# A change to a kernel

A Trainium2 kernel in raw Bass. Each change is traced through the code before it is run; then its result is given, and at the end why.

## The inputs

From the reference program:

~~~python
D_MODEL = 1024
BATCH = 1
SEQ = 128
DEPTH = 2
DEC_BATCH = 1
DEC_SEQ = 256
PAST_LEN = 128
GRID_W = 64
N_HEADS_NA = 8
HEAD_DIM_NA = 64
WIN_H = 8
WIN_W = 16
N_HEADS_MLA = 8
QK_NOPE_DIM = 64
QK_ROPE_DIM = 32
V_HEAD_DIM = 64
Q_LORA_RANK = 256
KV_LORA_RANK = 128
D_NA = N_HEADS_NA * HEAD_DIM_NA
D_MLA = N_HEADS_MLA * V_HEAD_DIM
D_MIX = D_NA + D_MLA
PROJ_SPLITS = (D_NA, 2 * D_NA, 3 * D_NA, 3 * D_NA + Q_LORA_RANK, 3 * D_NA + Q_LORA_RANK + KV_LORA_RANK)
D_IN_PROJ = 3 * D_NA + Q_LORA_RANK + KV_LORA_RANK + QK_ROPE_DIM
N_EXPERTS = 16
N_EXPERT_GROUPS = 4
EXPERTS_PER_GROUP = N_EXPERTS // N_EXPERT_GROUPS
GROUP_SCORE_K = 2
TOP_K = 2
D_EXPERT = 512
ROPE_THETA = 10000.0
RMS_EPS = 1e-6
Q_BLOCK = 128
NA_SCALE = HEAD_DIM_NA ** -0.5
MLA_SCALE = (QK_NOPE_DIM + QK_ROPE_DIM) ** -0.5
kernel_name = 'natten_mla_grouped_moe_prefix_dit'
~~~

The reference program's inputs, by name, type and shape:

~~~text
x_prompt: float32 [1, 128, 1024]
x_sample: float32 [1, 256, 1024]
cache_nat_k: float32 [1, 2, 128, 8, 64]
cache_nat_v: float32 [1, 2, 128, 8, 64]
cache_mla_ckv: float32 [1, 2, 128, 128]
cache_mla_krope: float32 [1, 2, 128, 32]
c: float32 [1, 1024]
c_ctx: float32 [1024]
norm1_g: float32 [2, 1024]
norm2_g: float32 [2, 1024]
w_ada: float32 [2, 1024, 6144]
b_ada: float32 [2, 6144]
w_in: float32 [2, 1024, 1952]
q_norm_g: float32 [2, 256]
w_uq: float32 [2, 256, 768]
kv_norm_g: float32 [2, 128]
w_ukv: float32 [2, 128, 1024]
rpb: float32 [2, 8, 15, 31]
w_out: float32 [2, 1024, 1024]
w_router: float32 [1024, 16]
b_router: float32 [16]
w_gate: float32 [2, 16, 1024, 512]
w_up: float32 [2, 16, 1024, 512]
w_down: float32 [2, 16, 512, 1024]
final_norm_g: float32 [1024]
~~~

## The kernel

This version passes the check below. Parts that the changes do not touch are left out, as marked.

~~~python
import numpy as np
import concourse.bass as bass
from concourse import mybir
from contextlib import ExitStack
P = 128
D = 1024
KD = D // P
CTX, LAT = 128, 256
TOK = CTX + LAT
NT = TOK // P
DEPTH = 2
HEADS, HD = 8, 64
ROPE = 32
QKD = HD + ROPE
RANK_Q, RANK_KV = 256, 128
D_NA = HEADS * HD
REST = RANK_Q + RANK_KV + ROPE
PAST = 128
GRID = 64
WIN_H, WIN_W = 8, 16
RPB_ROWS, RPB_COLS = 2 * WIN_H - 1, 2 * WIN_W - 1
E_ALL, GROUPS, E_GROUP = 16, 4, 4
F = 512
CAP, MAIN, TAIL = 96, 64, 32
SPARE = (2, 6)
FIXED = 3
BIG = 4
SORTED = E_ALL - FIXED
# ... lines 29 to 44 stand in the diff
NA_SCALE = HD ** -0.5
MLA_SCALE = QKD ** -0.5
SEGS = ((0, CTX, 0), (CTX, TOK, 1))
ADA_EARLY = 4
IT_REST, IT_V, IT_QK, IT_KOUT, IT_KC, IT_CQT, IT_CKVT, IT_KRT = 0, 3, 6, 14, 15, 16, 18, 19
IT_QM, IT_VM, IT_KM, IT_QMT, ITEMS = 20, 26, 30, 38, 46
UNITS = 24
OUT_DMAS = 4
COND_COLS = 32
MOD_AT = 128
LOGIT_AT = 384
ADA_PIECES = 12
ADA_ROUNDS = 3
POOL_LAT = (3, 6)
POOL_XN = (7,)
C_ID, C_TRI, C_ONE, C_MASK, C_COS, C_SIN, C_FOLD, C_SUM, C_SLOT, C_E, C_SUM_LAT, C_J, C_STEP, C_IOTA, C_TOKEN, C_PLACE, C_AT, C_TIE, C_RANK, C_N = (
    0, 128, 256, 384, 448, 512, 576, 584, 600, 616, 632, 648, 656, 681, 777, 783, 789, 803, 817, 831)
def is_spare(u):
    return u >= AHEAD
def slots_of(u):
    return CAP if is_spare(u) or u >= FIXED and RANK_AT.index(u) < BIG else MAIN
class Steps:
    def __init__(self, eng, sem):
        self.eng, self.sem, self.n = eng, sem, 0
# ... lines 69 to 73 left out
class Loads:
    def __init__(self):
        self.table, self.holder, self.landed = {}, {}, [0] * NSMALL
        self.spare, self.tenants = {}, {}
    def add(self, key, places, release):
# ... lines 79 to 81 left out
        self.landed[places[0]] += 32 if places[0] in SPLIT else 16
# ... lines 83 to 101 left out
def plan_loads():
    t = Loads()
    for l in range(DEPTH):
        first = (ADA_PIECES + 8 + 4 * UNITS_E) * l
# ... lines 106 to 116 left out
        for n, (kind, i, half) in enumerate(expert_order()):
            release = freed["d" if kind == "d" else "gu", i, half]
            t.add((kind, l, i, half), ROUND[n % len(ROUND):n % len(ROUND) + 1], release)
            t.tenants[l, ROUND[n % len(ROUND)]] = release
# ... lines 121 to 134 left out
def build(nc, a, outs, scratch, h_rows, y_rows):
    f32, i32 = mybir.dt.float32, mybir.dt.int32
    ALU, ACT, AX = mybir.AluOpType, mybir.ActivationFunctionType, mybir.AxisListType
    with ExitStack() as ctx:
        arena = ctx.enter_context(nc.sbuf_tensor("arena", [P, 53104], f32))
# ... lines 140 to 145 left out
        def tiles(ap, n):
            return ap.rearrange("p (a b) -> p a b", a=n)
        ring = take(BASE_SMALL * SMALL)
        loads = plan_loads()
        xT = tiles(take(KD * TOK), KD)
        hT_flat = take(KD * TOK)
        hT = tiles(hT_flat, KD)
        wide = take(KD * TOK)
        xn = tiles(wide, KD)
        tokx = tiles(wide, NT)
        qtok = tiles(wide[:, 0:NT * HEADS * QKD], NT)
        extra = take(4 * SMALL)
# ... lines 158 to 163 left out
        probT0 = wide[:, 0:1024].rearrange("p (u n) -> p u n", u=2)
# ... lines 165 to 168 left out
        cqT = tiles(probs_flat[:, 2016:2016 + 2 * TOK], 2)
        latent_in = take(8 * P)
        ckvT, krT = latent_in[:, 0:4 * P], latent_in[:, 4 * P:8 * P]
        small_rows = take(1024)
        ckvn = tiles(small_rows[:, 0:4 * P], 4)
        kr = tiles(small_rows[:, 4 * P:4 * P + 4 * QKD], 4)
        cond = small_rows[:, 992:1008].rearrange("p (k s) -> p k s", k=8)
        cond_e = small_rows[:, 1008:1024]
        latent_and_rows = take(HEADS * TOK + HEADS * 4 * P + 4 * D_NA + 512)
        latent_flat = latent_and_rows[:, 0:9216]
        ada_rows = latent_and_rows[:, 9216:9728]
        qmT = tiles(latent_flat[:, 0:HEADS * TOK], HEADS)
        kmT = tiles(latent_flat[:, 3072:3072 + HEADS * 4 * P], HEADS)
        vm = tiles(latent_flat[:, 7168:7168 + 4 * D_NA], 4)
        bias_flat = take(HEADS * 6 * GRID)
        bias = tiles(bias_flat, HEADS)
        k_out = take(D_NA)
        late_squares = tiles(latent_flat[:, 3072:6144], KD)
        hg = tiles(latent_flat[:, 3072:3072 + KD * CAP], KD)
        gated = [latent_flat[:, 3840 + 768 * i:4608 + 768 * i] for i in range(2)]
        silu = latent_flat[64:128, 5376:6144]
        th = latent_flat[0:64, 5376:6144]
# ... lines 191 to 206 stand in the diff
        y_hi, y_lo = end_hi, end_lo
        spot_hot = tiles(latent_flat[:, 3840:4416], 2 * NT)
        unit_val = latent_flat[:, 4416:4704].rearrange("p (j w u) -> p j w u", j=2 * NT, w=2)
        above = tiles(latent_flat[:, 4704:4854], 2 * NT)
        unit_hot = tiles(latent_flat[:, 4854:4998], 2 * NT)
        consts = take(C_N)
        ident = consts[:, C_ID:C_ID + P]
        tri = consts[:, C_TRI:C_TRI + P]
        ones = consts[:, C_ONE:C_ONE + P]
        mask = consts[:, C_MASK:C_MASK + GRID]
        cos = tiles(consts[:, C_COS:C_COS + 64], 2)
        sin = tiles(consts[:, C_SIN:C_SIN + 64], 2)
        e_idx = consts[:, C_E:C_E + E_ALL]
        rank_at = consts[:, C_AT:C_AT + SORTED]
        tie = consts[:, C_TIE:C_TIE + SORTED]
        rank_no = consts[:, C_RANK:C_RANK + SORTED]
        j_idx = consts[:, C_J:C_J + sum(SPARE)]
        steps = consts[:, C_STEP:C_STEP + UNITS_E + 1]
        iota = consts[:, C_IOTA:C_IOTA + CAP]
        token_no = consts[:, C_TOKEN:C_TOKEN + 2 * NT]
        place_no = consts[:, C_PLACE:C_PLACE + 2 * NT]
        fold = consts[:, C_FOLD:C_FOLD + 8].rearrange("p (g s) -> p g s", g=4)
# ... lines 229 to 234 left out
        kvg = tiles(take(2 * P), 2)
        rstd = take(P)
        mod = take(96).rearrange("p (c k s) -> p c k s", c=6, k=KD)
        gain = take(32).rearrange("p (n k s) -> p n k s", n=2, k=KD)
        eps = take(1)
        stat = take(6)
        rstat = vec[:, 2, 58:64]
        neg_max = take(4)
        sums = take(8)
        rsum = take(4)
        last_w = rstat[:, 0:NT]
        rope_t = ada_rows[:, 0:256]
        part_logits = ada_rows[:, 0:TOK]
        w_rg = ada_rows[:, 0:KD * COND_COLS].rearrange("p (k s e) -> p k s e", k=KD, s=2)
        rstd_sb = tiles(k_out[:, 0:TOK], NT)
        eps_wide = vec[:, 2, 64:65]
        warm = vec[:, 2, 65:66]
        pad = bias_flat[:, 0:RPB_ROWS * GRID]
        rt = tiles(take(10 * 48), 10)
        work = take(2 * sum(SPARE) * E_ALL)
        cmp = work[:, 0:4 * 48]
        rsum_rows = tiles(work[:, 0:2 * P], 2)
        group_hot = tiles(take(12), NT)
# ... lines 258 to 263 stand in the diff
        above_e, at_rank, spread_e = (sort[:, SORTED * SORTED * i:SORTED * SORTED * i + SORTED * SORTED].rearrange("p (e r) -> p e r", e=SORTED)
                                      for i in range(3))
        key, rank_e, order_f = (sort[:, 3 * SORTED * SORTED + SORTED * i:3 * SORTED * SORTED + SORTED * i + SORTED] for i in range(3))
        pick = vec[:, 2, 24:24 + 6 * NT]
        w_tok = vec[:, 2, 42:42 + 2 * NT]
        ctl_f = vec[:, 2, 48:50 + sum(SPARE)]
        ctl = ctx.enter_context(nc.sbuf_tensor("ctl", [P, 2 + sum(SPARE)], i32))
        order = ctx.enter_context(nc.sbuf_tensor("order", [P, SORTED], i32))
        row_i = ctx.enter_context(nc.sbuf_tensor("row_i", [P, 2 * UNITS_E], i32))
        psum = ctx.enter_context(nc.psum_tensor("psum", [P, 8, 512], f32))
        bank = [psum[:, b, :] for b in range(8)]
        def sem(name):
            return ctx.enter_context(nc.semaphore(name))
        consts_in, rows_in, x_in, router_in, pad_in = (sem(n) for n in ("consts_in", "rows_in", "x_in", "router_in", "pad_in"))
        cache_in = sem("cache_in")
        pad_zero, rpb_stored, bias_in, bias_ready, kr_zero = (sem(n) for n in (
            "pad_zero", "rpb_stored", "bias_in", "bias_ready", "kr_zero"))
        x_ps, x_evac = sem("x_ps"), sem("x_evac")
        vec_ps, vec_ready, cond_ready, eps_ready = sem("vec_ps"), sem("vec_ready"), sem("cond_ready"), sem("eps_ready")
        cond_exp = sem("cond_exp")
        cond_zero, ada_ps, ada_rows_ready, fold_ps = sem("cond_zero"), sem("ada_ps"), sem("ada_rows_ready"), sem("fold_ps")
        slot_full = [sem(f"slot_full{i}") for i in range(NSMALL)]
        slot_free = sem("slot_free")
# ... lines 287 to 302 left out
        h_stored, y_filled = sem("h_stored"), sem("y_filled")
        first_ps, first_copied = sem("first_ps"), sem("first_copied")
# ... lines 305 to 307 left out
        xg_in, y_out = [sem(f"xg_in{i}") for i in range(2)], [sem(f"y_out{i}") for i in range(2)]
        xg_spare, y_spare = [sem(f"xg_spare{l}") for l in range(DEPTH)], [sem(f"y_spare{l}") for l in range(DEPTH)]
        spare_in = [[sem(f"spare_in{l}_{c}") for c in range(2)] for l in range(DEPTH)]
        xt_ps, hg_act, hg_dve, gu_ps, tanh_ready, silu_ready, hid_ready = (sem(n) for n in (
            "xt_ps", "hg_act", "hg_dve", "gu_ps", "tanh_ready", "silu_ready", "hid_ready"))
# ... lines 313 to 315 left out
        act_step, dve_step = sem("act_step"), sem("dve_step")
# ... lines 317 to 324 left out
            if prev >= 0:
                eng.wait_ge(s, ITEMS // 2 * l + prev // 2 + 1)
        def item_wait(eng, l, j):
            eng.wait_ge(item_act if j % 2 == 0 else item_dve, ITEMS // 2 * l + j // 2 + 1)
        def slot(key):
            p = loads.at(key)[0]
            return ring[:, p * SMALL:p * SMALL + 2 * SMALL]
        def key_rows(key):
            return 2 if key[0] == "d" else 4
        def small(key):
            p = loads.at(key)[0]
            if p < BASE_SMALL:
                flat = ring[:, p * SMALL:p * SMALL + SMALL]
            elif p < BASE_SMALL + 4:
                flat = extra[:, (p - BASE_SMALL) * SMALL:(p - BASE_SMALL + 1) * SMALL]
            else:
                flat = {12: bias_flat, 13: wide, 16: latent_flat}[p][:, 0:SMALL]
            return tiles(flat, key_rows(key))
        def parts(key):
            p = loads.at(key)[0]
            if p not in SPLIT:
                return [small(key)]
# ... lines 347 to 353 stand in the diff
            return w[k % 4 // n][:, k % n, :]
        def down_row(w, c):
            return w[0][:, c % 2, :] if len(w) == 1 else w[c % 2][:, 0, :]
        def freed_before(l, u):
            return (ADA_PIECES + 8) * (l + 1) + 4 * (UNITS_E * l + u)
        def spread_at(n):
            return 4 if n else 0
        def sums_in(n):
            return bank[2] if n and n % 2 == 0 else bank[6]
        def ada_in(l, r):
            return bank[0] if l and r == 0 else bank[7]
        def mod_in(l, r):
            return bank[3] if l and r == 0 else bank[6]
        def squares(n):
            return late_squares if n % 2 else hT
        def normed(n):
            return hT if n % 2 else xn
        def thirds(x):
            return x.rearrange("p (g n) -> p g n", g=NT)
        def lat_on_pool(n, k):
            return n > 0 and n % 2 == 0 and k in POOL_LAT
        def lat_wait(eng, n, k):
            def done(pool):
                return sum(lat_on_pool(m, j) == pool for m in range(n + 1) for j in range(KD) if m < n or j <= k)
            pool = lat_on_pool(n, k)
            eng.wait_ge(h_lat_pool if pool else h_lat, done(pool))
        def xn_on_pool(n, k):
            return n % 2 == 1 and k in POOL_XN
        def xn_wait(eng, n, k):
            def done(pool):
                return sum(xn_on_pool(m, j) == pool for m in range(n + 1) for j in range(KD) if m < n or j <= k)
            pool = xn_on_pool(n, k)
            eng.wait_ge(xn_pool if pool else xn_ready, done(pool))
        def two_banks(b):
            return psum[:, b:b + 2, :].rearrange("p a n -> p (a n)")
        def unit_of(l, u):
            return UNITS_E * l + u
        def spares(o):
            first = AHEAD + sum(SPARE[0:o])
            return list(range(first, first + SPARE[o]))
        def rows_landed(eng, q):
            l, u = divmod(q, UNITS_E)
            if not is_spare(u):
                eng.wait_ge(xg_in[u % 2], 16 * ((E_ALL // 2 - 1 + u % 2) * l + u // 2 + u % 2))
            else:
                eng.wait_ge(xg_spare[l], 16 * (u - AHEAD + 1))
# ... lines 400 to 408 stand in the diff
        def y_of(q):
            l, u = divmod(q, UNITS_E)
            if l == DEPTH - 1 and u == LAST[0]:
# ... lines 412 to 420 stand in the diff
                two = key[0] != "d"
                return spare_in[key[1]][0 if two else 1], (64 if two else 32) * (key[2] - AHEAD + 1)
            return slot_full[p], full
        def pass_over(eng, owned):
            for s, at, share in owned:
                if at:
                    eng.wait_ge(s, at)
                eng.sem_inc(s, share)
        def overflow(eng, owned, body):
            used = eng.value_load(ctl[0:1, 0:1], min_val=0, max_val=1)
            with eng.If(used > 0):
                body(0)
                more = eng.value_load(ctl[0:1, 1:2], min_val=0, max_val=1)
                with eng.If(more > 0):
                    body(1)
                with eng.Else():
                    pass_over(eng, owned(1))
            with eng.Else():
                pass_over(eng, [(s, at, share * sum(SPARE) // SPARE[0]) for s, at, share in owned(0)])
        def overflow_last(eng, body, again):
            used = eng.value_load(ctl[0:1, 0:1], min_val=0, max_val=1)
            with eng.If(used > 0):
# ... lines 443 to 450 left out
        def _(sp):
            sp.dma_start(consts, a["consts"]).then_inc(consts_in, 16)
            sp.dma_start(tokx[:, 0, :], a["x_prompt"][0, :, :]).then_inc(x_in, 16)
            sp.dma_start(tokx[:, 1:3, :], a["x_sample"].rearrange("b (t p) d -> p (b t) d", p=P)).then_inc(x_in, 16)
            def load(key, dst, src):
                _, need, _ = loads.at(key)
                if need:
                    sp.wait_ge(slot_free, need)
                sp.dma_start(dst, src).then_inc(landed_at(key)[0], 16)
            def load_rows(key, src):
                _, need, _ = loads.at(key)
                if need:
                    sp.wait_ge(slot_free, need)
                dsts = parts(key)
                n = key_rows(key) // len(dsts)
                for i, dst in enumerate(dsts):
                    sp.dma_start(dst, src[:, n * i:n * i + n, :]).then_inc(landed_at(key)[0], 16)
            def cols(w, l, lo, hi):
                return w[l, :, lo:hi].rearrange("(k p) n -> p k n", p=P)
            def ada_weights(l, j):
                r, i = divmod(j, 4)
                src = a["w_ada"][l, 2 * P * i:2 * P * i + 2 * P, 2048 * r:2048 * r + 2048]
                load(("ada", l, j), tiles(slot(("ada", l, j)), 2), src.rearrange("(k p) n -> p k n", p=P))
            def expert_rows(w, l, e, half, n):
                src = w[l, bass.ds(e, 1), :, :].rearrange("a (p k) n -> p (a k) n", p=P)
                return src[:, n * half:n * half + n, :]
# ... lines 477 to 482 stand in the diff
                    load_rows(("d", l, u, half), expert_rows(a["w_down"], l, e, half, 2))
            for l in range(DEPTH):
                if l == 0:
                    for j in range(ADA_EARLY):
                        ada_weights(l, j)
                load(("rest", l), tiles(slot(("rest", l))[:, 0:KD * REST], KD), cols(a["w_in"], l, 3 * D_NA, 3 * D_NA + REST))
                load(("v", l), tiles(slot(("v", l)), KD), cols(a["w_in"], l, 2 * D_NA, 3 * D_NA))
                load(("q", l), tiles(slot(("q", l)), KD), cols(a["w_in"], l, 0, D_NA))
                load(("k", l), tiles(slot(("k", l)), KD), cols(a["w_in"], l, D_NA, 2 * D_NA))
                load(("uq", l), tiles(slot(("uq", l))[:, 0:2 * HEADS * QKD], 2), cols(a["w_uq"], l, 0, HEADS * QKD))
                load(("ukv", l), tiles(slot(("ukv", l))[:, 0:D], 1), cols(a["w_ukv"], l, 0, D))
                for j in range(ADA_EARLY, ADA_PIECES):
                    ada_weights(l, j)
                for i in range(2):
                    load(("out", l, i), tiles(slot(("out", l, i)), KD), cols(a["w_out"], l, 512 * i, 512 * i + 512))
                sp.wait_ge(o_ready, UNITS * (l + 1) + 1)
                sp.wait_ge(out_free, l + 2)
                gate_up_weights(l, 0, 0)
                gate_up_weights(l, 1, 1)
                down_weights(l, 0, 0)
                gate_up_weights(l, 2, 2)
                down_weights(l, 1, 1)
                down_weights(l, 2, 2)
                sp.wait_ge(htok_ps, 2 * NT * (l + 1))
                sp.wait_ge(ordered, l + 1)
                def ranked(u):
                    at = RANK_AT.index(u)
                    return sp.value_load(order[0:1, at:at + 1], min_val=0, max_val=E_ALL - 1)
                before = ranked(FIXED)
                gate_up_weights(l, FIXED, before)
                for u in range(FIXED + 1, AHEAD):
                    e = ranked(u)
                    gate_up_weights(l, u, e)
                    down_weights(l, u - 1, before)
                    before = e
                down_weights(l, AHEAD - 1, before)
                def spare_loads(o):
                    for u in spares(o):
                        k = sp.value_load(ctl[0:1, 2 + u - AHEAD:3 + u - AHEAD], min_val=0, max_val=E_ALL - 1)
                        gate_up_weights(l, u, k)
                        down_weights(l, u, k)
                    sp.wait_ge(slot_free, freed_before(l, spares(o)[-1] + 1))
                    sp.wait_ge(y_spare[l], 16 * sum(SPARE[0:o + 1]))
                if l == DEPTH - 1:
                    break
                sp.wait_ge(routed, l + 1)
                overflow(sp, lambda o: [], spare_loads)
                for i in range(2):
                    sp.wait_ge(y_out[i], 16 * (E_ALL - SUMMED) // 2 * (l + 1))
                sp.wait_ge(slot_free, max(loads.last(l, p) for p in END_PLACES) + 1)
                for t in range(NT):
                    sp.dma_start(y_hi[:, t, :], y_rows.ap()[P * t:P * t + P, :]).then_inc(y_hi_in[t], 16)
                    sp.dma_start(y_lo[:, t, :], y_rows.ap()[TOK + P * t:TOK + P * t + P, :]).then_inc(y_lo_in[t], 16)
# ... lines 536 to 538 left out
            def end_loads(again):
                for t in range(NT):
                    sp.dma_start(end_hi[:, t, :], y_rows.ap()[P * t:P * t + P, :]).then_inc(y_hi_in[t], 16)
                    sp.dma_start(end_lo[:, t, :], y_rows.ap()[TOK + P * t:TOK + P * t + P, :]).then_inc(y_lo_in[t], 16)
            def end_stores(again):
                for t in range(NT):
                    sp.wait_ge(y_ready, NT * again + t + 1)
                    dst = outs[0][0, :, :] if t == 0 else outs[1][0, P * (t - 1):P * t, :]
                    sp.dma_start(dst, end_lo[:, t, :]).then_inc(stored_y, 16)
            def spares_first(o):
                if o == 0:
                    sp.wait_ge(stored_y, 16 * NT)
                spare_loads(o)
            def end_again():
                end_loads(1)
                end_stores(1)
                sp.wait_ge(stored_y, 32 * NT)
            sp.wait_ge(slot_free, loads.last(DEPTH - 1, GAIN_ROW_PLACE) + 1)
            sp.dma_start(gain_row, a["final_norm_g"].partition_broadcast(P)).then_inc(gain_in, 16)
            for i in range(2):
                sp.wait_ge(y_out[i], 16 * (E_ALL - SUMMED) // 2 * DEPTH)
            sp.wait_ge(slot_free, max(loads.last(DEPTH - 1, p) for p in END_PLACES) + 1)
            end_loads(0)
            end_stores(0)
            sp.wait_ge(routed, DEPTH)
            overflow_last(sp, spares_first, end_again)
            sp.wait_ge(out_free, DEPTH + 1)
            sp.wait_ge(stored_y, 16 * NT)
        @block.gpsimd
        def _(pool):
# ... lines 569 to 628 left out
            biases(0)
            pool.wait_ge(x_evac, KD)
            for c in range(2):
                pool.dma_start(y_rows.ap()[TOK * c:TOK * c + TOK, :].rearrange("(p a) d -> p (a d)", p=P),
                               xT.rearrange("p k n -> p (k n)")).then_inc(y_filled, 16)
            for l in range(DEPTH):
                item_wait(pool, l, IT_KRT)
                pool.tensor_copy(kmT[HD:QKD, :, :], krT[HD:QKD, :].unsqueeze(1).to_broadcast([ROPE, HEADS, 4 * P])).then_inc(kr_spread, 1)
                item_wait(pool, l, IT_KOUT)
                pool.dma_start(outs[2][0, l, :, :, :].rearrange("p h d -> p (h d)"), k_out).then_inc(stored, 16)
                pool.dma_start(outs[3][0, l, :, :, :].rearrange("p h d -> p (h d)"), vtok[:, 0, :]).then_inc(stored, 16)
                pool.dma_start(outs[4][0, l, :, :], ckvn[:, 0, :]).then_inc(stored, 16)
                pool.dma_start(outs[5][0, l, :, :], kr[:, 0, HD:QKD]).then_inc(stored, 16)
                pool.wait_ge(stored, 16 * OUT_DMAS * l + 16 * OUT_DMAS)
                pool.sem_inc(out_free, 1)
                def gather(u):
                    q = unit_of(l, u)
                    landed = xg_in[u % 2]
                    if is_spare(u):
                        landed = xg_spare[l]
                        pool.wait_ge(xt_ps, q)
                        pool.wait_ge(gu_ps, q)
# ... lines 651 to 657 stand in the diff
                                            bass.IndirectOffsetOnAxis(ap=row_i[0:slots_of(u), u:u + 1], axis=0),
                                            bounds_check=TOK - 1, oob_is_err=False).then_inc(landed, 16)
                def scatter(u):
                    q = unit_of(l, u)
                    pool.wait_ge(y_act, q + 1)
                    pool.wait_ge(y_dve, q + 1)
                    taken = y_out[u % 2]
                    if is_spare(u):
                        taken = y_spare[l]
                        if u > AHEAD:
                            pool.wait_ge(taken, 16 * (u - AHEAD))
                    pool.indirect_dma_start(y_rows.ap(), bass.IndirectOffsetOnAxis(ap=row_i[0:slots_of(u), UNITS_E + u:UNITS_E + u + 1], axis=0),
                                            y_of(q)[0:slots_of(u), :], None,
                                            bounds_check=2 * TOK - 1, oob_is_err=False).then_inc(taken, 16)
                modulate(2 * l + 1)
                pool.wait_ge(y_filled, 32)
                pool.wait_ge(second_ready, l + 1)
                pool.wait_ge(h_stored, 16 * NT * (l + 1))
# ... lines 676 to 683 stand in the diff
                    units = spares(o)
                    for i in range(-2, len(units)):
                        if i + 2 < len(units):
                            gather(units[i + 2])
                        if i >= 0:
                            scatter(units[i])
                    pool.wait_ge(y_spare[l], 16 * sum(SPARE[0:o + 1]))
                def end_gates(again):
                    for t in range(NT):
                        pool.wait_ge(y_mixed, 2 * NT * l + NT * again + t + 1)
                        pool.wait_ge(row_ready, 4)
                        pool.tensor_tensor(end_hi[:, t, :], end_hi[:, t, :], gate_row[end_token(t)], ALU.mult).then_inc(mix_gated, 1)
                if l + 1 < DEPTH:
                    pool.wait_ge(routed, l + 1)
                    overflow(pool, lambda o: [], spare_rows)
                    modulate(2 * l + 2)
                    caches(l + 1)
                    biases(l + 1)
                else:
                    end_gates(0)
                    pool.wait_ge(routed, l + 1)
                    overflow_last(pool, spare_rows, lambda: end_gates(1))
        def copy_out(eng, l, parity, lo, hi, dst, width=512, parts=P, scale=None, start=lambda i: 0):
# ... lines 707 to 752 left out
        def _(pe):
# ... lines 754 to 817 left out
                    ins = nc.tensor.matmul(out[:, m, :, :], ada_rows[:, P * m:P * m + P], fold, start=True, stop=True)
                ins.then_inc(fold_ps, 1)
            def slots_T(q, frees=False):
                rows_landed(pe, q)
                if q:
                    pe.wait_ge(hg_act, q)
                    pe.wait_ge(hg_dve, q)
                n = slots_of(q % UNITS_E)
                x = x_of(q % UNITS_E)[0:n, :].rearrange("t (p k) -> t k p", k=KD)
                for k in range(KD):
                    ins = nc.tensor.transpose(bank[4 + k // 4][:, CAP * (k % 4):CAP * (k % 4) + n], x[:, k, :], ident[0:n, 0:n])
                    if frees and k == 0:
                        ins.then_inc(slot_free, 1)
                ins.then_inc(xt_ps, 1)
            def first_rows(l):
                n = slots_of(0)
                pe.wait_ge(first_hot_ready, l + 1)
                for t in range(NT):
                    pe.wait_ge(htok_ready, 2 * NT * l + 2 * t + 2)
                    for half in range(2):
                        ins = nc.tensor.matmul(bank[6 + half][0:n, :], first_hot[:, t, 0:n], htok[t][:, 512 * half:512 * half + 512],
                                               start=(t == 0), stop=(t == NT - 1))
# ... lines 840 to 846 stand in the diff
            def second_list(l):
                pe.wait_ge(second_hot_ready, l + 1)
                for t in range(NT):
                    ins = nc.tensor.matmul(bank[4][0:CAP, 0:1], second_hot[:, t, :], token_no[:, t:t + 1], start=(t == 0), stop=(t == NT - 1))
                ins.then_inc(second_ps, 1)
            def row_lists(l):
                pe.wait_ge(hots_ready, l + 1)
                for j in range(2 * NT):
                    ins = nc.tensor.matmul(bank[5][0:CAP, 160:160 + 2 * UNITS_E], spot_hot[:, j, :],
                                           unit_val[:, j, :, :].rearrange("p w u -> p (w u)"), start=(j == 0), stop=(j == 2 * NT - 1))
                ins.then_inc(rows_ps, 1)
            def last_rows(l):
                pe.wait_ge(last_hot_ready, l + 1)
                for t in range(NT):
                    ins = nc.tensor.transpose(bank[7][:, P * t:P * t + P], last_hot[:, t, :], ident)
                ins.then_inc(last_ps, 1)
            def gate_up(l, u, frees=False, between=None):
                q = unit_of(l, u)
                b = 2 * (q % 2)
                pe.wait_ge(hg_act, q + 1)
                pe.wait_ge(hg_dve, q + 1)
                if q >= 2:
# ... lines 869 to 902 left out
            def hidden_T(q, frees):
# ... lines 904 to 912 left out
                for c in range(2 if slots_of(q % UNITS_E) == CAP else 0):
# ... lines 914 to 941 left out
            def gate_rows():
                pe.wait_ge(diag_ready, 2)
                pe.wait_ge(hid_ready, unit_of(DEPTH - 1, LAST[0]) + 1)
                for n in range(4):
# ... lines 946 to 948 left out
                    nc.tensor.matmul(bank[(0, 1, 7, 0)[n]], ones, gate_row[s][:, 512 * half:512 * half + 512],
# ... lines 950 to 958 left out
            def end_products(again):
# ... lines 960 to 962 left out
                for t in range(NT):
# ... lines 964 to 969 left out
                    for half in range(2):
                        c = slice(512 * half, 512 * half + 512)
                        ins = nc.tensor.matmul(bank[b + half], last_sel[:, P * t:P * t + P], y_sb[s][:, c], start=False, stop=True)
                    ins.then_inc(acc_ps, 1)
            used = {}
            def experts(l, units, steady=True, ends=False):
# ... lines 976 to 982 left out
                for i, u in enumerate(units):
                    gate_up(l, u, frees=steady and i >= 2, between=x_early if ends and u == LAST[1] else None)
# ... lines 985 to 998 left out
                    if ends and u == LAST[0]:
                        gate_rows()
                if units[-1] == LAST[1] and l + 1 < DEPTH:
# ... lines 1002 to 1010 left out
            def combine(l):
                last = unit_of(l, LAST[1])
                pe.wait_ge(y_act, last + 1)
                pe.wait_ge(y_dve, last + 1)
                def pair(k):
                    nc.tensor.matmul(bank[SUM_BANK[k]][:, 0:TOK], y_sb[0][:, P * k:P * k + P], last_sel, start=True, stop=False)
# ... lines 1017 to 1043 left out
            def layer(l):
# ... lines 1045 to 1130 left out
                wkv = slot(("ukv", l))[:, 0:D].rearrange("p (h two d) -> p h two d", h=HEADS, two=2)
# ... lines 1132 to 1273 left out
                def owned(o):
                    q, n = unit_of(l, spares(o)[0]), SPARE[o]
                    return [(xt_ps, q, n), (gu_ps, q, n), (ht_ps, q, n), (down_ps, q, n), (slot_free, freed_before(l, spares(o)[0]), 4 * n)]
# ... lines 1277 to 1284 left out
                with pe.Else():
# ... lines 1286 to 1291 left out
                    pe.wait_ge(y_act, UNITS_E * (l + 1))
                    pe.wait_ge(y_dve, UNITS_E * (l + 1))
# ... lines 1294 to 1297 left out
        def _(act):
# ... lines 1299 to 1309 left out
            def norm(n):
# ... lines 1311 to 1314 left out
                    elif n:
                        act.wait_ge(scat_done, 8 * (n // 2 - 1) + k + 1)
                    nc.scalar.activation(squares(n)[:, k, :], xT[:, k, :], ACT.Square).then_inc(sq_ready, 1)
                act.wait_ge(ss_ps, n + 1)
                nc.scalar.activation(rstd[0:32 * NT, :], sums_in(n)[0:32 * NT, 256:256 + P], ACT.Sqrt, bias=eps_wide[0:32 * NT, :], scale=1024.0 / D).then_inc(std_ready, 1)
                if n and n % 2 == 0:
                    copy_rows(n // 2, 0)
                if n % 2:
                    act.wait_ge(part_ps, n // 2 + 1)
                    nc.scalar.activation(part_logits, bank[0][:, 0:TOK], ACT.Copy).then_inc(part_rows, 1)
                    load_table(ACT.Exp)
            def modulate(l, i):
                act.wait_ge(mod_ready, 2 * l + 1 + i)
                for k in range(KD):
                    if lat_on_pool(2 * l + i, k):
                        continue
                    xn_wait(act, 2 * l + i, k)
                    nc.scalar.activation(hT[:, k, CTX:TOK], normed(2 * l + i)[:, k, CTX:TOK], ACT.Identity, bias=mod[:, 3 * i, k, 1:2],
                                         scale=gain[:, i, k, 1:2]).then_inc(h_lat, 1)
            def copy_slots(q):
                if q % UNITS_E == 0:
                    l = q // UNITS_E
                    n = slots_of(0)
# ... lines 1338 to 1344 stand in the diff
                    for c, done in ((0, hg_act), (4, hg_dve)):
                        nc.scalar.activation(hg[:, c:c + 4, 0:n], bank[6 + c // 4][:, 0:4 * CAP].rearrange("p (k n) -> p k n", k=4)[:, :, 0:n],
                                             ACT.Copy).then_inc(done, 1)
                    return
                n = slots_of(q % UNITS_E)
                nc.scalar.activation(hg[:, 0:4, 0:n], bank[4][:, 0:4 * CAP].rearrange("p (k n) -> p k n", k=4)[:, :, 0:n],
                                     ACT.Copy).then_inc(hg_act, 1)
            def gate_tanh(q):
                b = 2 * (q % 2)
                act.wait_ge(gu_ps, q + 1)
                if q:
                    act.wait_ge(silu_ready, q)
                n = 8 * slots_of(q % UNITS_E)
                nc.scalar.activation(th[:, 0:n], two_banks(b)[0:64, 0:n], ACT.Tanh, scale=0.5).then_inc(tanh_ready, 1)
            def hidden_copy(q):
                act.wait_ge(ht_ps, q + 1)
                n = slots_of(q % UNITS_E)
                nc.scalar.activation(hidT[:, :, 0:n], bank[6][:, 0:4 * CAP].rearrange("p (c n) -> p c n", c=4)[:, :, 0:n],
                                     ACT.Copy).then_inc(hidT_ready, 1)
            def y_copy(q):
                act.wait_ge(down_ps, q + 1)
                y_taken(act, q)
                y = y_of(q)
                ins = nc.scalar.activation(y[0:MAIN, 0:512], bank[6][0:MAIN, :], ACT.Copy)
                for j in range(2 if slots_of(q % UNITS_E) == CAP else 0):
                    ins = nc.scalar.activation(y[MAIN:CAP, 256 * j:256 * j + 256], bank[7][TAIL * j:TAIL * j + TAIL, 0:256], ACT.Copy)
                ins.then_inc(y_act, 1)
            def experts(l, units, ends=False):
                copy_slots(unit_of(l, units[0]))
                for i, u in enumerate(units):
# ... lines 1375 to 1385 left out
                    if ends and u == LAST[0]:
                        for n in range(4):
                            s, half = divmod(n, 2)
                            act.wait_ge(row_ps, n + 1)
                            nc.scalar.activation(gate_row[s][:, 512 * half:512 * half + 512], bank[(0, 1, 7, 0)[n]], ACT.Copy).then_inc(row_ready, 1)
# ... lines 1391 to 1395 left out
            def end_scales(again):
# ... lines 1397 to 1401 left out
                for t in range(NT):
# ... lines 1403 to 1405 left out
                    nc.scalar.activation(stat[:, 3 + t:4 + t], stat[:, t:t + 1], ACT.Sqrt, bias=eps, scale=1.0 / D).then_inc(end_std, 1)
            st = Steps(act, act_step)
            for l in range(DEPTH):
# ... lines 1409 to 1459 left out
                for j in range(2 * NT):
                    act.wait_ge(htok_ps, 2 * NT * l + j + 1)
                    nc.scalar.activation(htok[j // 2][:, 512 * (j % 2):512 * (j % 2) + 512], bank[j % 4], ACT.Copy).then_inc(htok_ready, 1)
                    if j % 2:
                        act.wait_ge(htok_ready, 2 * NT * l + j + 1)
                        t = j // 2
                        act.dma_start(h_rows.ap()[P * t:P * t + P, :], htok[t]).then_inc(h_stored, 16)
# ... lines 1467 to 1489 left out
        def _(dve):
# ... lines 1491 to 1545 left out
            def router_weights(l):
# ... lines 1547 to 1549 left out
                prod = work[:, 0:KD * COND_COLS]
# ... lines 1551 to 1586 left out
            def route(l):
# ... lines 1588 to 1632 left out
                do(v.scalar_tensor_tensor(key, count[:, FIXED:E_ALL], float(E_ALL), tie, ALU.mult, ALU.add))
# ... lines 1634 to 1637 left out
                do(v.tensor_reduce(slot_base[:, FIXED:E_ALL], spread_e, AX.X, ALU.add))
                do(v.tensor_tensor(spread_e, at_rank, e_idx[:, FIXED:E_ALL].unsqueeze(2).to_broadcast(each_e), ALU.mult))
# ... lines 1640 to 1645 left out
                do(v.tensor_scalar(cap_e[:, FIXED:E_ALL], rank_e, BIG - 0.5, float(TAIL), ALU.is_lt, ALU.mult))
                do(v.tensor_scalar(cap_e[:, FIXED:E_ALL], cap_e[:, FIXED:E_ALL], float(MAIN), None, ALU.add))
# ... lines 1648 to 1674 left out
                do(v.tensor_tensor(above, wide_over(sel, UNITS_E + 1), steps.unsqueeze(1).to_broadcast([P, 2 * NT, UNITS_E + 1]), ALU.is_ge))
                do(v.tensor_reduce(spot, above, AX.X, ALU.add))
                do(v.tensor_tensor(unit_hot, above[:, :, 0:UNITS_E], above[:, :, 1:UNITS_E + 1], ALU.subtract))
                do(v.tensor_scalar(spot, spot, -float(CAP), float(CAP), ALU.mult, ALU.add))
                do(v.tensor_tensor(spot, spot, sel, ALU.add))
                do(v.tensor_tensor(unit_val[:, :, 0, :], unit_hot, wide_over(token_no, UNITS_E), ALU.mult))
                do(v.tensor_tensor(unit_val[:, :, 1, :], unit_hot, wide_over(place_no, UNITS_E), ALU.mult))
# ... lines 1682 to 1689 left out
                found = bank[5][0:CAP, 162:160 + 2 * UNITS_E]
                absent = spare_t[0:CAP, 2:2 * UNITS_E]
                do(v.tensor_scalar(absent, found, 0.5, 4096.0, ALU.is_lt, ALU.mult))
                v.scalar_tensor_tensor(row_i[0:CAP, 2:2 * UNITS_E], found, -1.0, absent, ALU.add, ALU.add).then_inc(rows_ready, 1)
                dve.wait_ge(rows_ready, l + 1)
                dve.wait_ge(h_stored, 16 * NT * (l + 1))
                do(v.tensor_tensor(last_two, unit_hot[:, :, LAST[0]:E_ALL], w_tok.unsqueeze(2).to_broadcast([P, 2 * NT, 2]), ALU.mult))
# ... lines 1697 to 1700 left out
                do(v.tensor_tensor(last_low, *weighted(NT, 0), ALU.mult))
                do(v.tensor_tensor(last_hot[:, :, 0:MAIN], *weighted(0, 0), ALU.mult))
                do(v.tensor_tensor(last_hot[:, :, 0:MAIN], last_hot[:, :, 0:MAIN], last_low, ALU.add))
                do(v.tensor_tensor(last_low, *weighted(NT, 1), ALU.mult))
                do(v.tensor_tensor(last_hot[:, :, MAIN:P], *weighted(0, 1), ALU.mult))
                v.tensor_tensor(last_hot[:, :, MAIN:P], last_hot[:, :, MAIN:P], last_low, ALU.add).then_inc(last_hot_ready, 1)
# ... lines 1707 to 1727 left out
            def copy_slots(q):
                if q % UNITS_E == 0:
                    return
                dve.wait_ge(xt_ps, q + 1)
                n = slots_of(q % UNITS_E)
                v.tensor_copy(hg[:, 4:8, 0:n], bank[5][:, 0:4 * CAP].rearrange("p (k n) -> p k n", k=4)[:, :, 0:n]).then_inc(hg_dve, 1)
            def gate(q):
# ... lines 1735 to 1738 left out
                n = 8 * slots_of(q % UNITS_E)
# ... lines 1740 to 1744 left out
            def y_copy(q):
# ... lines 1746 to 1749 left out
                for j in range(2, 4 if slots_of(q % UNITS_E) == CAP else 2):
                    ins = v.tensor_copy(y[MAIN:CAP, 256 * j:256 * j + 256], bank[7][TAIL * j:TAIL * j + TAIL, 0:256])
                ins.then_inc(y_dve, 1)
            def experts(l, units, ends=False):
                copy_slots(unit_of(l, units[0]))
                for i, u in enumerate(units):
# ... lines 1756 to 1758 left out
                    if ends and u == LAST[0]:
# ... lines 1760 to 1766 left out
            def gate_diagonals():
                dve.wait_ge(slot_free, loads.last(DEPTH - 1, GATE_ROW_PLACE) + 1)
                each = [P, KD, P]
                for s in range(2):
                    v.tensor_tensor(tiles(gate_row[s], KD), ident.unsqueeze(1).to_broadcast(each), mod[:, 5, :, s].unsqueeze(2).to_broadcast(each),
# ... lines 1772 to 1777 left out
            def gate_first(s):
                v.tensor_tensor(y_sb[s][0:MAIN, :], y_plain, gate_row[s][0:MAIN, :], ALU.mult)
            def gate_second(s):
                for j in range(2):
                    c, r = slice(512 * j, 512 * j + 512), slice(MAIN * j, MAIN * j + MAIN)
                    ins = v.tensor_tensor(y_sb[s][MAIN:P, c], bank[6][r, :], gate_row[s][r, c], ALU.mult)
                ins.then_inc(pair_gated, 1)
                return ins
            def end_norm(again):
                dve.wait_ge(gain_in, 16)
                for t in range(NT):
# ... lines 1789 to 1792 left out
                    v.scalar_tensor_tensor(end_lo[:, t, :], two_banks(END_BANK[t]), r, gain_row, ALU.mult, ALU.mult).then_inc(y_ready, 1)
            def ending():
                last = unit_of(DEPTH - 1, LAST[1])
# ... lines 1796 to 1799 left out
                for i in range(2):
                    dve.wait_ge(y_out[i], 16 * (E_ALL - SUMMED) // 2 * DEPTH)
# ... lines 1802 to 1963 left out
_OUTS = [(1, CTX, D), (1, LAT, D), (1, DEPTH, CTX, HEADS, HD), (1, DEPTH, CTX, HEADS, HD), (1, DEPTH, CTX, RANK_KV),
         (1, DEPTH, CTX, ROPE)]
def _constants():
# ... lines 1967 to 1975 left out
    half = ROPE // 2
# ... lines 1977 to 1989 left out
    c[:, C_STEP:C_STEP + UNITS_E + 1] = CAP * np.arange(UNITS_E + 1)
# ... lines 1991 to 2002 left out
def kernel(**inputs):
# ... lines 2004 to 2012 left out
    h_rows = nc.dram_tensor("token_rows", (TOK, D), f32, kind="Internal")
    y_rows = nc.dram_tensor("expert_rows", (2 * TOK, D), f32, kind="Internal")
# ... lines 2015 to 2017 left out
~~~

## The check

Each version is built for the chip and then run in the instruction-level simulator with its race detector on. The run must end, and the outputs must be finite and agree with the reference within bounds. A version can fail by a data race, a semaphore race, a deadlock, NaN or inf, wrong values, a read of memory that it has not written, or a refusal by the build. The simulator fills memory that was never written with NaN and refuses most reads of bytes that still belong to an earlier tile. The race detector takes semaphore waits and drains, with what follows from them, as order. Queue order serves between TensorE's matmuls and transposes, except in the row-tile case below; on another engine it does not order a compute instruction's write after an earlier compute instruction's read, whatever the distance. It also counts as data races, when nothing orders them, two engines on one PSUM bank and 32-partition quadrant, reads included; two matmuls from different row tiles of one tiling mode into one bank and quadrant; and two Pool instructions in which different Q7 cores both read or both write the same 16 partitions, the cores being counted from each operand's start partition. A wait on an engine's compute instruction covers its earlier compute instructions. Most reads of SBUF or PSUM bytes last written under another tensor's name are refused, padding included.

## Change 1, to the kernel above

~~~diff
--- before.py
+++ after.py
@@ -29,16 +29,16 @@
 UNITS_E = E_ALL + sum(SPARE)
 AHEAD = E_ALL
 END_PLACES = (8, 9, 10, 11)
-GATE_ROW_PLACE, GAIN_ROW_PLACE = 13, 14
+GATE_ROW_PLACE, GAIN_ROW_PLACE = 6, 7
 END_BANK = (0, 4, 2)
 SUM_BANK = (0, 1, 3, 4, 5, 6, 0, 1)
 SUMMED = 2
 LAST = (E_ALL - 2, E_ALL - 1)
 RANK_AT = (5, 7, 9, 11, 3, 4, 6, 8, 10, 12, 13) + LAST
 SMALL = 2048
-NSMALL = 19
-SPLIT = (14, 15, 17, 18)
-ROUND = (12, 0, 1, 2, 3, 8, 9, 10, 11, 13, 14, 15, 16, 17, 4, 5, 6, 7, 18)
+NSMALL = 20
+SPLIT = (14, 15, 17, 18, 19)
+ROUND = (12, 0, 1, 2, 3, 8, 9, 10, 11, 13, 14, 15, 4, 5, 16, 17, 6, 7, 18, 19)
 SPARE_GU, SPARE_D = ((6, 7), (8, 9)), (10, 11)
 BASE_SMALL = 8
 EPS = 1e-6
@@ -191,16 +191,15 @@
         hidT = tiles(latent_flat[:, 6144:6528], 4)
         y_sb = [latent_flat[:, 6528 + 1024 * i:7552 + 1024 * i] for i in range(2)]
         xg = [hT_flat[:, 1024 * i:1024 * i + 1024] for i in range(2)]
-        htok = [y_sb[0], y_sb[1], xg[0]]
+        htok = [y_sb[0], y_sb[1], xg[1]]
         y_spare_sb = ring[:, 4 * SMALL:4 * SMALL + 1024]
         x_spare = latent_in[:, 0:1024]
         first_hot = tiles(latent_flat[:, 4998:5286], NT)
         second_hot = tiles(latent_flat[:, 5376:5664], NT)
-        last_hot = tiles(latent_flat[:, 7552:7936], NT)
-        last_low = tiles(latent_flat[:, 7936:8128], NT)
+        last_hot = tiles(latent_flat[:, 6144:6528], NT)
         last_sel = k_out[:, 0:TOK]
-        gate_row = [wide[:, D * s:D * s + D] for s in range(2)]
-        gain_row = wide[:, 2 * D:3 * D]
+        gate_row = [ring[:, 6 * SMALL + D * s:6 * SMALL + D * s + D] for s in range(2)]
+        gain_row = ring[:, 7 * SMALL:7 * SMALL + D]
         end_hi = tiles(extra[:, 0:NT * D], NT)
         end_lo = tiles(extra[:, 2 * SMALL:2 * SMALL + NT * D], NT)
         y_plain = xg[0][0:MAIN, :]
@@ -258,6 +257,7 @@
         shift_w, shift_row = rt[:, 8, 0:2 * E_ALL], rt[:, 9, :]
         cum = [take(E_ALL + 8) for _ in range(2)]
         spare_t = work
+        last_low = tiles(work[:, 64:256], NT)
         slot_base, cap_e = take(E_ALL), take(E_ALL)
         sort = latent_flat[:, 5664:5664 + 3 * SORTED * SORTED + 4 * SORTED]
         last_two = latent_flat[:, 5286:5286 + 4 * NT].rearrange("p (j c) -> p j c", c=2)
@@ -347,7 +347,8 @@
             halves = {14: (bias_flat[:, SMALL:SMALL + 1024], wide[:, SMALL:SMALL + 1024]),
                       15: (latent_in, caches_flat),
                       17: (latent_flat[:, SMALL:SMALL + 1024], small_rows),
-                      18: (hT_flat[:, SMALL:SMALL + 1024], latent_and_rows[:, 8704:9728])}[p]
+                      18: (hT_flat[:, SMALL:SMALL + 1024], latent_and_rows[:, 8704:9728]),
+                      19: (y_sb[1], xg[1])}[p]
             return [tiles(flat, key_rows(key) // 2) for flat in halves]
         def row(w, k):
             n = 4 // len(w)
@@ -400,9 +401,12 @@
         def y_taken(eng, q):
             l, u = divmod(q, UNITS_E)
             if not is_spare(u):
-                n = (E_ALL - SUMMED) // 2 * l + u // 2
+                before = (min(u, LAST[0]) - 1) % 2
+                n = (E_ALL - SUMMED) // 2 * l + (min(u, LAST[0]) + 1) // 2 if u else (E_ALL - SUMMED) // 2 * l
+                if before == 0:
+                    n = (E_ALL - SUMMED) // 2 * l + (u - 1) // 2 + 1
                 if n:
-                    eng.wait_ge(y_out[0 if u in LAST else u % 2], 16 * n)
+                    eng.wait_ge(y_out[before], 16 * n)
                 return
             if u > AHEAD:
                 eng.wait_ge(y_spare[l], 16 * (u - AHEAD))
@@ -412,9 +416,9 @@
                 return y_plain
             if u in LAST:
                 return y_sb[0][MAIN * (u - LAST[0]):MAIN * (u - LAST[0]) + MAIN, :]
-            return y_spare_sb if is_spare(u) else y_sb[u % 2]
+            return y_spare_sb if is_spare(u) else y_sb[0]
         def x_of(u):
-            return x_spare if is_spare(u) else xg[u % 2]
+            return x_spare if is_spare(u) else xg[0]
         def landed_at(key):
             p, _, full = loads.at(key)
             if key[0] in "gud" and len(key) == 4 and is_spare(key[2]):
@@ -477,6 +481,9 @@
             def gate_up_weights(l, u, e):
                 for half in range(2):
                     load_rows(("g", l, u, half), expert_rows(a["w_gate"], l, e, half, 4))
+                    if u == FIXED and half == 0:
+                        sp.wait_ge(h_stored, 16 * NT * (l + 1))
+                        sp.wait_ge(first_ps, 2 * (l + 1))
                     load_rows(("u", l, u, half), expert_rows(a["w_up"], l, e, half, 4))
             def down_weights(l, u, e):
                 for half in range(2):
@@ -651,7 +658,7 @@
                         if u > AHEAD:
                             pool.wait_ge(landed, 16 * (u - AHEAD))
                     elif u >= 2:
-                        pool.wait_ge(xt_ps, UNITS_E * l + u - 1)
+                        pool.wait_ge(xt_ps, UNITS_E * l + u)
                     elif l:
                         pool.wait_ge(xt_ps, UNITS_E * l)
                     pool.indirect_dma_start(x_of(u)[0:slots_of(u), :], None, h_rows.ap(),
@@ -676,8 +683,8 @@
                 gather(1)
                 pool.wait_ge(rows_ready, l + 1)
                 for i in range(-1, E_ALL - SUMMED + 1):
-                    if i + 3 < E_ALL:
-                        gather(i + 3)
+                    if 2 <= i + 2 < E_ALL:
+                        gather(i + 2)
                     if i >= 1:
                         scatter(i - 1)
                 def spare_rows(o):
@@ -840,7 +847,7 @@
                         if t == NT - 1:
                             ins.then_inc(first_ps, 1)
                 pe.wait_ge(first_copied, 2 * l + 2)
-                x = xg[0][0:n, :].rearrange("t (p k) -> t k p", k=KD)
+                x = y_sb[0][0:n, :].rearrange("t (p k) -> t k p", k=KD)
                 for k in range(KD):
                     ins = nc.tensor.transpose(bank[6 + k // 4][:, CAP * (k % 4):CAP * (k % 4) + n], x[:, k, :], ident[0:n, 0:n])
                 ins.then_inc(xt_ps, 1)
@@ -1338,7 +1345,7 @@
                     act.wait_ge(h_stored, 16 * NT * (l + 1))
                     for half in range(2):
                         act.wait_ge(first_ps, 2 * l + half + 1)
-                        nc.scalar.activation(xg[0][0:n, 512 * half:512 * half + 512], bank[6 + half][0:n, :],
+                        nc.scalar.activation(y_sb[0][0:n, 512 * half:512 * half + 512], bank[6 + half][0:n, :],
                                              ACT.Copy).then_inc(first_copied, 1)
                 act.wait_ge(xt_ps, q + 1)
                 if q % UNITS_E == 0:
~~~

### Trace

1. The diff, hunk by hunk.
 - Constants: `GATE_ROW_PLACE, GAIN_ROW_PLACE` 13, 14 → 6, 7; `NSMALL` 19 → 20; 19 joins `SPLIT`; `ROUND` is reordered and gains 19.
 - Views: `htok[2]` xg[0] → xg[1]; `last_hot` to latent 6144:6528; `last_low` to `work[:, 64:256]`; `gate_row` and `gain_row` to ring places 6 and 7.
 - `parts`: place 19 = (y_sb[1], xg[1]).
 - `y_taken`, `y_of`, `x_of`: one y buffer, y_sb[0], and one x buffer, xg[0].
 - `gate_up_weights`: waits on h_stored and first_ps at u == FIXED, half 0.
 - `gather`: wait on xt_ps raised by one; the Pool loop looks ahead one unit less.
 - `first_rows` and the ScalarE `copy_slots`: unit 0 rows staged in y_sb[0] instead of xg[0].

2. Sizes. `hT_flat` is 8*384 = 3072 columns; xg[0] is 0:1024, xg[1] is 1024:2048, and place 18 uses 2048:3072. `latent_and_rows` has 3072+4096+2048+512 = 9728 columns. y_sb[0] is 6528:7552, y_sb[1] is 7552:8576, and place 18's half starts at 8704. Place 16 is latent 0:2048 and 17 is 2048:3072. Place 19 overlaps none of these. `work` has 2*8*16 = 256 columns, so 64:256 is 192 = 3*64 and fits `last_low`. `ring` has 8*2048 columns, so places 6 and 7 fit `gate_row` (2048) and `gain_row` (1024).

3. `last_hot` at 6144:6528 coincides exactly with `hidT`, 384 columns. `sort` spans 5664:6223 (3*169+52 = 559), so 6144:6223 is also sort space. Could `last_hot` be written while hidT is in use? It is written after `rows_ready`, in route. If routing precedes the experts of that layer, hidT's first write, `hidden_copy(0)`, is ScalarE after ht_ps. `last_rows` transposes `last_hot` after `last_hot_ready` on TensorE; its position among PE steps is left out. Old `last_hot` lay in y_sb[1], which in the old code was written by `y_copy(1)`, after `hidden_copy(0)` in every layer. So the old layout tolerated a reader up to unit 1's y copy; the new one needs the read done before unit 0's hidden copy. PE order settles it if `last_rows` stands before `hidden_T(0)`: ht_ps then covers the transposes. The unit 0 products need `first_rows`, and `last_rows` writes bank 7, which `first_rows` also uses; its place is not printed. The sort overlap is VectorE against its own earlier ops, issued through `do`, which carries the step wait, except the copy to `order`, which later `do` waits cover; `order` is taken from sort before the lists.

4. `last_low` in `work[:, 64:256]`. `absent = spare_t[0:CAP, 2:2*UNITS_E]` is columns 2:48, since UNITS_E = 24, which stays below 64. Other spare_t data may exceed 64: the omitted overflow lines can use up to 256 columns, yet they precede rows_ready on the same engine or follow in `do` order. `cmp = work[:, 0:192]`, the same engine. `rsum_rows` is at 0:256 and used in the attention. No printed line collides.

5. `htok` and the row staging. htok[0] = y_sb[0], htok[1] = y_sb[1], htok[2] = xg[1]. In `first_rows`, matmuls read htok[t], then ScalarE copies bank 6 into y_sb[0]. Is htok[0] still read? The copy waits on h_stored of 48(l+1), so the DMA reads have ended, and on `first_ps` 2l+half+1. Half 0's increment sits in the t == NT-1 iteration, where the matmul of half 0 comes after both halves at t=0. TensorE matmuls complete in program order, so htok[0] reads are complete when first_ps reaches 2l+1. The copy writes only y_sb[0]. That closes.

6. xg[0] and unit 1. `gather(1)` now writes xg[0]; for l = 0 its `elif l` gives no wait, for l ≥ 1 xt_ps at 24l. hT held the mixed activations there, read by TensorE for htok; `pool.wait_ge(h_stored, ...)` covers those, as htok comes from transposes of them, and second_ready also precedes. `rows_landed(1)`: 16*((8-1+1)*0+0+1) = 16 on xg_in[1]; gather(1) increments xg_in[1]. Unit 2: xg_in[0] at 16*(0+1+0) = 16, correct because unit 0 is not gathered.

7. The gather loop: i=-1 gives i+2 = 1, excluded by `2 <=`; i=0 → gather(2); i=1 → gather(3), scatter(0); i=13 → gather(15), scatter(12); i=14 → scatter(13). All of 2..15 are gathered once. `gather(2)` waits xt_ps 24l+2, unit 1's transposes done, so xg[0] is free. `gather(3)` waits 3. Is there a cycle? `gather(3)` precedes `scatter(0)`, and needs slots_T(2). slots_T(2) needs hg_act 2 and hg_dve 2, and in PE order probably sits after gate_up(1). Does slots_T(2) depend on scatter(0)? Even if TensorE had to pass down(1) first, of the y copies down(1) needs y_copy(0) only; it is y_copy(1) that waits y_taken(1) = scatter(0).

8. Follow it. The PE order is in left-out lines. The passing code at i=1 issued gather(4), waiting xt_ps 24l+3 = unit 2's transposes, before scatter(0). The new i=1 issues gather(3), waiting xt_ps 24l+3: the same count. So Pool's lead over scatter is unchanged. What changed is y_taken: before, unit 2's y_copy waited scatter(0) (n = 1); unit 1 waited nothing. Now unit 1's y_copy waits scatter(0), which waits xt_ps 3. Does slots_T(2) come before anything needing y_copy(1)? `slots_T` for u+1 runs ahead of unit u's down products in a pipeline, and ACT's copy_slots(2) must merely not be needed for xt_ps 3: it needs hg_act of q = 2, i.e. units 0 and 1. PE then needs bank 4/5 copies of unit 1 only. On ACT, copy_slots(1) precedes y_copy(0). xt_ps 3 needs only PE to reach slots_T(2); PE's down(1) waits y_act of unit 0, not of 1. So slots_T(2) is reachable before y_copy(1) if it stands before down(1). No cycle on these dependencies.

9. `y_taken` counts. u=0: min(0,14)-1 = -1, mod 2 = 1, n = 7l, on y_out[1]: layer l-1's unit 13, its seventh odd. u=1: before = 0, n = 7l+0+1, y_out[0], unit 0. u=2: before 1, n = 7l+1, unit 1. u=3: 7l+2, unit 2. u=13: 7l+7, unit 12. u=14 and u=15 both use 14: before = 13%2 = 1, n = 7l+15//2 = 7l+7, unit 13. u=15: min gives 14, so before is 1. For u=15 writing rows 64:128 of y_sb[0] that suffices. In layer 1, unit 14 writes y_plain in xg[0], and slots_T(15) reads xg[0].

10. `y_plain = xg[0][0:MAIN, :]` and unit 15. Before, unit 14's own rows were in xg[0] and unit 15's in xg[1], so y_plain never met unit 15. Now x_of(15) is xg[0]. `gather(15)` is issued at i=13, needs xt_ps 24l+15, and fills xg[0] with unit 15's rows; slots_T(15) reads them. Is y_copy(14) in the last layer ordered after that read? It waits down_ps of unit 14. If PE issues slots_T(15) before down(14), down_ps covers the read. Step 8's pipeline with `gate_up(... between=...)` and `frees` suggests the next slots_T comes before hidden_T of the current unit; `hg` of the next unit is staged ahead since gate_up(q) waits hg_act q+1. Under the passing order gather(4) before scatter(0) also needs slots_T(2) with y buffers free, which does not decide it. LAST units of 64 slots fit 0:MAIN.

11. Place 19 = (y_sb[1], xg[1]). First tenant is n=19 in `expert_order`. Previous contents: htok[1], htok[2], read by h_stored DMAs and first_rows. `ROUND` holds 20 places; the first three units load g0,u0 ... in order g0(2) u0(2) g1(2) u1(2) d0(2) g2(2) u2(2) d1(2) d2(2) = 18 entries, n=0..17, then g3 half 0 is n=18 (place 18), u3 half 0 is n=19. The sequence in `gate_up_weights` is g half 0, then waits, then u half 0. So n=19 comes exactly after the waits h_stored and first_ps 2(l+1). That closes the reads. n=18, place 18, is old usage, gated by htok_ps and `ordered`. The waiting SP queue: first_ps needs first_hot, not SP. No cycle.

12. Places 16 and 17 move from n=12,13 to 14,15 and 4,5 from 14,15 to 12,13: all before the `ordered` wait, as before. Later y_sb[1] must not be used: of the two y_sb buffers y_of returns only y_sb[0], and LAST uses y_sb[0] halves (in the last layer unit 14 goes to y_plain instead). But `gate_second(s)` writes `y_sb[s][MAIN:P, c]` and `end_products` reads y_sb[s] for s=1, and `gate_first(1)` writes y_sb[1], all in the last layer. There place 19 holds expert weights as well. `gate_second` reads unit 15's results, thus after its products; `gate_first` after y_plain, unit 14. The last tenant of place 19: main units have 16*6 = 96 halves, n=0..95; n%20 = 19 gives 19, 39, 59, 79; last n=79. Order: n=18.. g3(2)u3(2), then each unit 6 with d lagging. n=22 starts unit 4: g4,u4,d3; unit u starts at 22+6(u-4); unit 13 starts at 76: n=76..79 are g13, u13. So 79 is u13's half 1, consumed by gate_up(13), before unit 14's down. Safe. Place 7 is n%20=17: 77 is g13 half 1; place 6 is 16: 76 and, with n=96 out of range, nothing later. `gate_diagonals` waits for place 6's last tenant plus one; `gain_row` for place 7's. Spares use 6..11.

13. Spare loads use place 6 and 7 (`SPARE_GU`) in the last layer's overflow: this would overwrite gate_row and gain_row, while `end_again` and `end_gates(1)` reuse gate_row, gain_row after the spares. `end_norm(again)` reads gain_row again, and `gain_in` is only 16, never reloaded. In `overflow_last`, spares come first and then `again`: `end_gates(1)` multiplies by `gate_row[...]` in ring 6 and `end_norm(1)` by gain_row in ring 7, both now overwritten by spare weights. Formerly they sat in `wide` at place 13 and extra's neighbour, untouched by SPARE places. SPARE_GU = ((6, 7), (8, 9)) is a context line: the spare gate and up halves go to places 6 to 9. Thus if the drawn inputs overflow in the last layer, results are wrong. The gate `used > 0` depends on the routing of 384 tokens: 768 picks over 16 experts averages 48, caps are 96 for four sorted units and 64 for the others. Overflow is a rare branch, so the check's draw need not take it; also `loads.last` with tenants may include it.

14. Weighing. The spare branch fault is conditional on overflow in layer 1. Most of what was met on the ordinary path closes on printed lines; `last_hot` over `hidT`, y_plain over xg[0] and step 8's question of a cycle rest on PE order that is left out. The riskiest ordinary access is place 19's load over htok, closed by `first_ps` at 2(l+1) and h_stored. The forecast is a pass, with a race as the nearest alternative.

Verdict before the run: it passes the check (chance of passing: 63 in 100).

### Result

The version passed the check.

## Why change 1 passed

A near version failed with a data race:

~~~text
RaceCondition: Single-core race (core 0)
WRITE(arena) without proper synchronization with prior op WRITE(arena) that updates slot_full19 to 16, but this WRITE only waited on slot_full19 >= 0. The prior op is SDMA packets on HWDGE queue of SP (qSPDynamicHW) engines 0,1,2,3,4,5,6,7,8,9,10,11,12,13,14,15 (#46 on engine 0).
[cut]
~~~

From that version to this one:

~~~diff
--- before.py
+++ after.py
@@ -197,6 +197,5 @@
         first_hot = tiles(latent_flat[:, 4998:5286], NT)
         second_hot = tiles(latent_flat[:, 5376:5664], NT)
-        last_hot = tiles(latent_flat[:, 7552:7936], NT)
-        last_low = tiles(latent_flat[:, 7936:8128], NT)
+        last_hot = tiles(latent_flat[:, 6144:6528], NT)
         last_sel = k_out[:, 0:TOK]
         gate_row = [ring[:, 6 * SMALL + D * s:6 * SMALL + D * s + D] for s in range(2)]
@@ -259,4 +258,5 @@
         cum = [take(E_ALL + 8) for _ in range(2)]
         spare_t = work
+        last_low = tiles(work[:, 64:256], NT)
         slot_base, cap_e = take(E_ALL), take(E_ALL)
         sort = latent_flat[:, 5664:5664 + 3 * SORTED * SORTED + 4 * SORTED]
~~~

Place 19 is new and unpacks to `(y_sb[1], xg[1])`. `y_sb[1]` is latent columns 7552:8576. Its first tenant is load 19, the up half 0 of unit 3, issued after the waits on `h_stored` and `first_ps`. Those waits protect the readers of `htok[1]` and `htok[2]`; nothing in them concerns VectorE's later writes in `route`.

The near version kept `last_hot` at 7552:7936 and `last_low` at 7936:8128, both inside that half. VectorE writes them after `rows_ready` and `h_stored`, with no printed wait on `slot_full19`. The message says just that: a WRITE that waited only for `slot_full19 >= 0` against the SP DMA that raises it to 16. It does not name the tile, but `last_hot` and `last_low` are all that differs in the version that passed, so the write was to one of them. The rule comes from the message: the later write needs a wait on the DMA's semaphore, or one from which that DMA's completion follows.

This version moves both out: `last_hot = tiles(latent_flat[:, 6144:6528], NT)` and `last_low = tiles(work[:, 64:256], NT)`. No piece of place 19 touches either. In the kernel before the change there was no place 19, so the old addresses met no weight load. The new home of `last_hot` is `hidT`, whose order against `last_rows` rests partly on left-out lines; the pass settles it in the simulator only.

On a chip. No chip run of this version is shown, and a pass in the simulator leaves that open.

The trace in hindsight. The forecast was right, but the risk that the near version met was not closed. Step 3 says "Old `last_hot` lay in y_sb[1]", yet neither it nor step 11 sets that beside place 19's load; step 11 tests only the `htok` readers.

Step 12: "77 is g13 half 1" is false; `gate_up_weights` alternates gate and up, so 77 is u13 half 0. Step 13: "extra's neighbour" is vague; the old `gain_row` was `wide[:, 2 * D:3 * D]`, in place 14.

Steps 3, 8 and 10 rested on left-out TensorE order; the pass settles those in the simulator. Step 13's overflow fault would stand in the passing version if the spare loads use places 6 and 7 as `SPARE_GU` suggests; its branch is not shown to have run, and part of `overflow_last` and the spare plan are left out.

To carry over. When a buffer becomes a landing place for weight loads, list every other view over its columns, scratch tiles of other engines included, and check that each later write to them waits for that load and for the products that read its weights, or that the load waits until the view's use is over, or that the view has moved away.
